# A change to a kernel

A Trainium2 kernel in Tile for eight cores. Each change is traced through the code before it is run; then its result is given, and at the end why.

## The inputs

From the reference program:

~~~python
D_MODEL = 1024
BATCH = 1
SEQ = 256
DEPTH = 2
CHUNK = 64
N_META = 16
SSM_WIDTH = D_MODEL // 2
SSM_GROUP = 16
N_SSM_GROUPS = SSM_WIDTH // SSM_GROUP
SSM_STATE = 64
HEAD_DIM = 64
ATTN_HEADS = (D_MODEL // 2) // HEAD_DIM
ATTN_WIDTH = ATTN_HEADS * HEAD_DIM
Q_BLOCK = 128
D_FF = 2816
N_BRANCH = 2
RMS_EPS = 1e-6
DT_MIN, DT_MAX = 1e-3, 1e-1
IN_WIDTH = SSM_WIDTH + 3 * ATTN_WIDTH + ATTN_HEADS + N_BRANCH * D_MODEL
kernel_name = "hybrid_s5_fox_macaron_meta"
~~~

The reference program's inputs, by name, type and shape, before any split over the cores:

~~~text
x: bfloat16 [1, 256, 1024]
meta: bfloat16 [16, 1024]
g_ffn1: bfloat16 [2, 1024]
w1_gate: bfloat16 [2, 1024, 2816]
w1_up: bfloat16 [2, 1024, 2816]
w1_down: bfloat16 [2, 2816, 1024]
g_mix: bfloat16 [2, 1024]
w_in: bfloat16 [2, 1024, 4104]
b_gate: bfloat16 [2, 2048]
b_f: bfloat16 [2, 8]
ssm_a_re: bfloat16 [2, 32, 64]
ssm_a_im: bfloat16 [2, 32, 64]
ssm_log_dt: bfloat16 [2, 32]
ssm_b_re: bfloat16 [2, 32, 64, 16]
ssm_b_im: bfloat16 [2, 32, 64, 16]
ssm_c_re: bfloat16 [2, 32, 16, 64]
ssm_c_im: bfloat16 [2, 32, 16, 64]
ssm_d: bfloat16 [2, 512]
w_glu: bfloat16 [2, 512, 1024]
w_br_a: bfloat16 [2, 512, 1024]
w_br_b: bfloat16 [2, 512, 1024]
w_o: bfloat16 [2, 1024, 1024]
g_ffn2: bfloat16 [2, 1024]
w2_gate: bfloat16 [2, 1024, 2816]
w2_up: bfloat16 [2, 1024, 2816]
w2_down: bfloat16 [2, 2816, 1024]
g_final: bfloat16 [1024]
~~~

## The kernel

This version passes the check below. Parts that the changes do not touch are left out, as marked.

~~~python
import math
import ml_dtypes
import numpy as np
import concourse.bass as bass
from concourse import mybir
S8 = ("core_a", "core_b", "hbm")
BF = mybir.dt.bfloat16
F32 = mybir.dt.float32
H = mybir.dt.float16
I32 = mybir.dt.int32
AF = mybir.ActivationFunctionType
ALU = mybir.AluOpType
AX = mybir.AxisListType
L = 272
NM = 16
EPS = 1e-6
NEG = -1e30
PRE = 1.0 / 32
def input_shard_spec():
    return {
        "w1_gate": (None, None, S8), "w1_up": (None, None, S8), "w1_down": (None, None, S8),
        "w2_gate": (None, None, S8), "w2_up": (None, None, S8), "w2_down": (None, None, S8),
        "b_f": (None, S8),
        "ssm_a_re": (None, S8, None), "ssm_a_im": (None, S8, None), "ssm_log_dt": (None, S8),
        "ssm_b_re": (None, S8, None, None), "ssm_b_im": (None, S8, None, None),
        "ssm_c_re": (None, S8, None, None), "ssm_c_im": (None, S8, None, None),
        "ssm_d": (None, S8),
        "w_br_a": (None, None, S8), "w_br_b": (None, None, S8), "w_o": (None, None, S8),
    }
class Chunk:
    def __init__(self, name, start, meta):
        self.name = name
        self.start = start
        self.meta = meta
    @property
    def T(self):
        return 128 + self.meta
    def drop_meta(self):
        return Chunk(self.name, self.start + self.meta, 0)
    @property
    def sl(self):
        return slice(self.start, self.start + self.T)
def kernel(tc, ins, outs):
    nc = tc.nc
    from contextlib import ExitStack
    with ExitStack() as es:
        _body(tc, nc, ins, outs, es)
def _body(tc, nc, ins, outs, es):
    per = es.enter_context(tc.sbuf_pool(name="per", bufs=1))
    wk = es.enter_context(tc.sbuf_pool(name="wk", bufs=2))
    psg = es.enter_context(tc.psum_pool(name="psg", bufs=3))
    psd = es.enter_context(tc.psum_pool(name="psd", bufs=2))
    pss = es.enter_context(tc.psum_pool(name="pss", bufs=3))
    V, A, G, PE, SP = nc.vector, nc.scalar, nc.gpsimd, nc.tensor, nc.sync
    cnt = [0]
    def P(shape, dt, name):
        return per.tile(shape, dt, name=name)
    def W(shape, dt, tag, bufs=None):
        cnt[0] += 1
        kw = {} if bufs is None else {"bufs": bufs}
        return wk.tile(shape, dt, name=f"{tag}_{cnt[0]}", tag=tag, **kw)
    def PS(pool, shape, dt, tag):
        cnt[0] += 1
        return pool.tile(shape, dt, name=f"{tag}_{cnt[0]}", tag=tag)
    pid = SP.partition_id()
    SYNC = mybir.DependencyInfo(mybir.DependencyClass.Sync, mybir.DependencyReason.DATA)
    NOSYNC = mybir.DependencyInfo(mybir.DependencyClass.NoSync, mybir.DependencyReason.DATA)
    bulk = []
    depth = [8]
    def load(out, in_):
        d = SP.dma_start(out=out, in_=in_)
        if len(bulk) >= depth[0]:
            tc.add_manual_dep(d.ins, bulk[-depth[0]].name, SYNC, reason="bounded weight prefetch")
        bulk.append(d.ins)
        return d
    cn = np.zeros((128, 566), np.float32)
    ii = np.arange(128)[:, None]
# ... lines 78 to 82 left out
            cn[:, 528 + j * 4 + g] = ((ii[:, 0] // 64) + 2 * j == g)
    for g in range(4):
        cn[:, 536 + g] = (ii[:, 0] // 16 == g)
    cn[:, 540:550] = 16 * np.arange(10)
    cn[:, 550:566] = np.arange(16)
    cdram = nc.inline_tensor(cn.astype(ml_dtypes.bfloat16), name="constblock")
    xt = P([128, 2, 1024], BF, "xt")
    xm = P([16, 1024], BF, "xm")
    xo = P([128, 2, 128], BF, "xo")
    xmo = P([16, 128], BF, "xmo")
    cb = P([128, 566], BF, "cb")
    gst = P([8, 128], BF, "gst")
    A.dma_start(out=cb[:], in_=cdram[:, :])
    SP.dma_start(out=xt[:, 0, :], in_=ins["x"][0, 0:128, :])
    A.dma_start(out=xm[:], in_=ins["meta"][:, :])
    SP.dma_start(out=gst[:], in_=ins["g_ffn1"][0].rearrange("(k p) -> k p", p=128))
    SP.dma_start(out=xt[:, 1, :], in_=ins["x"][0, 128:256, :])
    prm = P([128, 3, 4], BF, "prm")
    bst = P([128, 2, 4, 16], BF, "bst")
    cstt = P([64, 2, 2, 64], BF, "cstt")
    dst = P([64, 2], BF, "dst")
    bfb = P([128, 2], BF, "bfb")
    bg = P([128, 2, 2], BF, "bg")
    gown = P([128, 7], BF, "gown")
    wts = {}
    def own(n):
        return bass.ds(pid * n, n)
    with nc.allow_non_contiguous_dma(reason="small parameter columns"):
        for i, n in enumerate(("ssm_a_re", "ssm_a_im")):
            SP.dma_start(out=prm[:, i, :].rearrange("q (l j) -> q l j", l=2),
                         in_=ins[n].rearrange("l (j g) p -> (g p) l j", g=2))
        for g in range(2):
            SP.dma_start(out=prm[64 * g:64 * g + 64, 2, :].rearrange("q (l j) -> q l j", l=2),
                         in_=ins["ssm_log_dt"].rearrange("l (j g) -> g l j", g=2)[g:g + 1].to_broadcast([64, 2, 2]))
    def load_ffn(l, w):
        kw = {"tag": f"ffw{l}{w}"[:3] + ("X" if (l, w) in ((0, 1), (1, 2)) else f"{l}{w}")}
        g = per.tile([128, 8, 352], BF, name=f"wg{l}{w}", tag="g" + kw["tag"])
        u = per.tile([128, 8, 352], BF, name=f"wu{l}{w}", tag="u" + kw["tag"])
        d = per.tile([118, 8, 3, 128], BF, name=f"wd{l}{w}", tag="d" + kw["tag"])
        gs = ins[f"w{w}_gate"][l].rearrange("(k p) f -> p k f", p=128)
        us = ins[f"w{w}_up"][l].rearrange("(k p) f -> p k f", p=128)
        for k in (0, 4):
            load(g[:, k:k + 4, :], gs[:, k:k + 4, :])
        for k in (0, 4):
            load(u[:, k:k + 4, :], us[:, k:k + 4, :])
        if (l, w) == (0, 1):
            mix_params()
        ds = ins[f"w{w}_down"][l].rearrange("(r q) f -> r q f", r=8)
        for r in (0, 4):
            load(d[0:117, r:r + 4, :, :].rearrange("m r j f -> m r (j f)"),
                 ds[r:r + 4, 0:351, :].rearrange("r (m j) f -> m r (j f)", j=3))
        load(d[117:118, :, 0, :], ds[:, 351:352, :].rearrange("r m f -> m r f"))
        if (l, w) == (0, 1):
            own_params()
        wts[l, w] = (g, u, d)
    def load_mix(l):
        wi = P([128, 8, 513], BF, f"wi{l}")
        src = ins["w_in"][l].rearrange("(k p) f -> p k f", p=128)
        for (o, base, st, n) in ((0, 0, 64, 64), (64, 512, 64, 64), (128, 1024, 64, 64),
                                 (192, 1536, 64, 64), (256, 2048, 1, 1), (257, 2056, 128, 128), (385, 3080, 128, 128)):
            for k in ((0,) if n < 128 else (0, 4)):
                k2 = 8 if n < 128 else k + 4
                load(wi[:, k:k2, o:o + n], src[:, k:k2, bass.ds(pid * st + base, n)])
        wgl = P([64, 8, 128], BF, f"wgl{l}")
        gsrc = ins["w_glu"][l].rearrange("(r p) f -> p r f", p=64)
        load(out=wgl[:, :, 0:64], in_=gsrc[:, :, bass.ds(pid * 64, 64)])
        load(out=wgl[:, :, 64:128], in_=gsrc[:, :, bass.ds(pid * 64 + 512, 64)])
        wbr = P([128, 8, 128], BF, f"wbr{l}")
        load(out=wbr[0:64], in_=ins["w_br_a"][l].rearrange("(r p) f -> p r f", p=64))
        load(out=wbr[64:128], in_=ins["w_br_b"][l].rearrange("(r p) f -> p r f", p=64))
        wo = P([128, 8, 128], BF, f"wo{l}")
        for k in (0, 4):
            load(wo[:, k:k + 4, :], ins["w_o"][l].rearrange("(k p) f -> p k f", p=128)[:, k:k + 4, :])
        wts[l, "m"] = (wi, wgl, wbr, wo)
    def own_params():
        SP.dma_start(out=xo[:], in_=ins["x"][0, :, own(128)].rearrange("(a p) f -> p a f", p=128))
        SP.dma_start(out=xmo[:], in_=ins["meta"][:, own(128)])
        with nc.allow_non_contiguous_dma(reason="small parameter columns"):
            for i, n in enumerate(("g_ffn1", "g_mix", "g_ffn2")):
                SP.dma_start(out=gown[:, 2 * i:2 * i + 2], in_=ins[n][:, own(128)].rearrange("l p -> p l"))
            SP.dma_start(out=gown[:, 6:7], in_=ins["g_final"][own(128)].unsqueeze(1))
    def mix_params():
        with nc.allow_non_contiguous_dma(reason="small parameter columns"):
            for i, n in enumerate(("ssm_b_re", "ssm_b_im")):
                SP.dma_start(out=bst[:, i, :, :], in_=ins[n].rearrange("l (j g) p c -> (g p) (l j) c", g=2))
            for i, n in enumerate(("ssm_c_re", "ssm_c_im")):
                SP.dma_start(out=cstt[:, i, :, :], in_=ins[n].rearrange("l g c p -> (g c) l p"))
            SP.dma_start(out=bfb[:], in_=ins["b_f"].rearrange("l h -> h l").to_broadcast([128, 2]))
            SP.dma_start(out=dst[:], in_=ins["ssm_d"].rearrange("l c -> c l"))
            SP.dma_start(out=bg[:], in_=ins["b_gate"].rearrange("l (h f) -> l h f", h=2)[:, :, own(128)].rearrange("l h p -> p l h"))
# ... lines 173 to 180 left out
    ident = cb[:, 0:128]
    U = cb[:, 128:400]
    maskb = cb[:, 400:528]
    mB = cb[:, 528:536].rearrange("p (j g) -> p j g", j=2)
    mC = cb[0:64, 536:540]
    idf = P([128, 128], F32, "idf")
    G.tensor_copy(idf[:], ident)
    identf = idf[:]
# ... lines 189 to 195 left out
    onesb = P([128, 1], BF, "onesb")
# ... lines 197 to 202 left out
    gcol = P([128, 8], F32, "gcol")
    V.tensor_scalar(out=gcol[:], in0=pt[:], scalar1=PRE, scalar2=None, op0=ALU.mult)
    MAGIC = 12582912.0
    TWO_PI = 6.2831845
    pf = P([128, 3, 4], F32, "pf")
    V.tensor_copy(pf[:], prm[:])
    are, aim = pf[:, 0, :], pf[:, 1, :]
    sp = P([128, 16, 4], F32, "sp")
    dt, lr, mag, th, rn, fr, s1, c1, abr, abi, den, rden, t0, t1, cr, ci = [sp[:, i, :] for i in range(16)]
    A.activation(dt, pf[:, 2, :], AF.Exp)
    V.tensor_tensor(out=lr, in0=are, in1=dt, op=ALU.mult)
    A.activation(mag, lr, AF.Exp)
    V.tensor_tensor(out=th, in0=aim, in1=dt, op=ALU.mult)
    V.tensor_scalar(out=th, in0=th, scalar1=1.0 / (2 * math.pi), scalar2=None, op0=ALU.mult)
    V.tensor_scalar(out=rn, in0=th, scalar1=MAGIC, scalar2=MAGIC, op0=ALU.add, op1=ALU.subtract)
    V.tensor_tensor(out=fr, in0=th, in1=rn, op=ALU.subtract)
# ... lines 219 to 222 left out
    tb0 = P([128, 2, 4, 26], F32, "tb0")
    V.tensor_tensor(out=ang[:, 0], in0=io[:].unsqueeze(1).to_broadcast([128, 4, 26]),
                    in1=fr.unsqueeze(2).to_broadcast([128, 4, 26]), op=ALU.mult)
    V.tensor_scalar(out=angr[:, 0], in0=ang[:, 0], scalar1=MAGIC, scalar2=MAGIC, op0=ALU.add, op1=ALU.subtract)
    V.tensor_tensor(out=ang[:, 0], in0=ang[:, 0], in1=angr[:, 0], op=ALU.subtract)
    V.tensor_scalar(out=ang[:, 1], in0=ang[:, 0], scalar1=0.25, scalar2=None, op0=ALU.add)
    V.tensor_scalar(out=angr[:, 1], in0=ang[:, 1], scalar1=MAGIC, scalar2=MAGIC, op0=ALU.add, op1=ALU.subtract)
    V.tensor_tensor(out=ang[:, 1], in0=ang[:, 1], in1=angr[:, 1], op=ALU.subtract)
    A.activation(tb0[:], ang[:], AF.Sin, scale=TWO_PI)
    magb, cosT, sinT, BT, CT, DT = [], [], [], [], [], []
    h32 = P([128, L], F32, "h32")
    ssA = P([128, 2], F32, "ssA0")
    ssB = P([128, 2], F32, "ssB0")
    V.memset(ssA[:], 0.0)
    V.memset(ssB[:], 0.0)
    junk = W([128, 1024], BF, "junk", 1)
    A.activation(junk[:], xt[:, 0, :], AF.Square, accum_out=ssA[:, 0:1])
    junk2 = W([16, 1024], BF, "junk", 1)
    A.activation(junk2[:], xm[:], AF.Square, accum_out=ssA[0:16, 1:2])
    hA = P([128, 8, 146], H, "hA0")
    hB = P([128, 8, 130], H, "hB0")
    for q in range(2):
        pk = PS(psg, [128, 4, 144], BF, "gu")
# ... lines 246 to 252 left out
    junk3 = W([128, 1024], BF, "junk", 1)
    A.activation(junk3[:], xt[:, 1, :], AF.Square, accum_out=ssB[:, 0:1])
    for q in range(2):
        pk = PS(psd, [128, 4, 128], BF, "dn")
# ... lines 257 to 259 left out
        for k in range(4):
            kk = 4 * q + k
            A.activation(hB[:, kk, 0:128], pk[:, k, :], AF.Copy, scale=gcol[:, kk:kk + 1])
    def own_setup():
        po = PS(pss, [128, L], BF, "sm")
        PE.transpose(po[:, 0:16], xmo[:], ident[0:16, 0:16])
        for a in range(2):
            PE.transpose(po[:, 16 + 128 * a:144 + 128 * a], xo[:, a, :], ident)
        A.copy(h32[:], po[:])
        V.tensor_scalar(out=gof[:], in0=gown[:], scalar1=PRE, scalar2=None, op0=ALU.mult)
        V.tensor_scalar(out=bgf[:], in0=bg[:], scalar1=0.5, scalar2=None, op0=ALU.mult)
        V.tensor_copy(bff[:], bfb[:])
        V.tensor_scalar(out=nbff[:], in0=bff[:], scalar1=-1.0, scalar2=None, op0=ALU.mult)
    gof = P([128, 7], F32, "gof")
    bgf = P([128, 2, 2], F32, "bgf")
    bff = P([128, 2], F32, "bff")
    nbff = P([128, 2], F32, "nbff")
    chA = Chunk("A", 0, NM)
    chB = Chunk("B", NM + 128, 0)
    def build_tables(l):
        mb = P([128, 2, 144], F32, f"magb{l}")
        G.tensor_copy(mb[:], sp[:, 2, 2 * l:2 * l + 2].unsqueeze(2).to_broadcast([128, 2, 144]))
        magb.append(mb)
        sT = P([128, 2, 160], H, f"sinT{l}")
        cT = P([128, 2, 160], H, f"cosT{l}")
        sh = [128, 2, 10, 16]
        q = slice(2 * l, 2 * l + 2)
        sa, ca = [tb0[:, i, q, 0:10].unsqueeze(3).to_broadcast(sh) for i in range(2)]
        sb_, cb_ = [tb0[:, i, q, 10:26].unsqueeze(2).to_broadcast(sh) for i in range(2)]
        for (dst_, p, r, op) in ((sT, (sa, cb_), (ca, sb_), ALU.add), (cT, (ca, cb_), (sa, sb_), ALU.subtract)):
            xa = W(sh, F32, "tabx", 1)
            xb = W(sh, F32, "tabr", 1)
            G.tensor_tensor(out=xa[:], in0=p[0], in1=p[1], op=ALU.mult)
            G.tensor_tensor(out=xb[:], in0=r[0], in1=r[1], op=ALU.mult)
            G.tensor_tensor(out=dst_[:].rearrange("p j (a b) -> p j a b", b=16), in0=xa[:], in1=xb[:], op=op)
        sinT.append(sT)
        cosT.append(cT)
    def ssm_coef():
        V.tensor_tensor(out=abr, in0=mag, in1=tb0[:, 1, :, 11], op=ALU.mult)
        V.tensor_tensor(out=abi, in0=mag, in1=tb0[:, 0, :, 11], op=ALU.mult)
        V.tensor_tensor(out=den, in0=are, in1=are, op=ALU.mult)
        V.tensor_tensor(out=t0, in0=aim, in1=aim, op=ALU.mult)
        V.tensor_tensor(out=den, in0=den, in1=t0, op=ALU.add)
        V.reciprocal(rden, den)
        V.tensor_scalar(out=abr, in0=abr, scalar1=-1.0, scalar2=None, op0=ALU.add)
        V.tensor_tensor(out=t0, in0=abr, in1=are, op=ALU.mult)
        V.tensor_tensor(out=t1, in0=abi, in1=aim, op=ALU.mult)
        V.tensor_tensor(out=t0, in0=t0, in1=t1, op=ALU.add)
        V.tensor_tensor(out=cr, in0=t0, in1=rden, op=ALU.mult)
        V.tensor_tensor(out=t0, in0=abi, in1=are, op=ALU.mult)
        V.tensor_tensor(out=t1, in0=abr, in1=aim, op=ALU.mult)
        V.tensor_tensor(out=t0, in0=t0, in1=t1, op=ALU.subtract)
        V.tensor_tensor(out=ci, in0=t0, in1=rden, op=ALU.mult)
    def build_bcd(l):
        bt = P([64, 2, 2, 128], BF, f"BT{l}")
        pb = PS(pss, [64, 2, 2, 128], BF, "sm")
        for j in range(2):
            cre, cim = sp[:, 14, 2 * l + j:2 * l + j + 1], sp[:, 15, 2 * l + j:2 * l + j + 1]
            b_re, b_im = bst[:, 0, 2 * l + j, :], bst[:, 1, 2 * l + j, :]
            tb = W([128, 2, 16], F32, "tb")
            V.tensor_scalar(out=tb[:, 0, :], in0=b_im, scalar1=cim, scalar2=None, op0=ALU.mult)
            V.scalar_tensor_tensor(out=tb[:, 0, :], in0=b_re, scalar=cre, in1=tb[:, 0, :], op0=ALU.mult, op1=ALU.subtract)
            V.tensor_scalar(out=tb[:, 1, :], in0=b_re, scalar1=cim, scalar2=None, op0=ALU.mult)
            V.scalar_tensor_tensor(out=tb[:, 1, :], in0=b_im, scalar=cre, in1=tb[:, 1, :], op0=ALU.mult, op1=ALU.add)
            for c in range(2):
                bd = W([128, 4, 16], BF, "bd")
                V.tensor_tensor(out=bd[:], in0=tb[:, c, :].unsqueeze(1).to_broadcast([128, 4, 16]),
                                in1=mB[:, j, :].unsqueeze(2).to_broadcast([128, 4, 16]), op=ALU.mult)
                PE.transpose(pb[:, j, c, :], bd[:].rearrange("p g c -> p (g c)"), ident)
        V.tensor_copy(bt[:], pb[:])
        BT.append(bt)
        ct = P([128, 2, 3, 64], BF, f"CT{l}")
        pc = PS(pss, [128, 2, 2, 64], BF, "sm")
        for c in range(2):
            cd = W([64, 4, 64], BF, "cd")
            V.tensor_tensor(out=cd[:], in0=cstt[:, c, l, :].unsqueeze(1).to_broadcast([64, 4, 64]),
                            in1=mC.unsqueeze(2).to_broadcast([64, 4, 64]), op=ALU.mult)
            for j in range(2):
                PE.transpose(pc[:, j, c, :], cd[:, 2 * j:2 * j + 2, :].rearrange("p g c -> p (g c)"), ident[0:64, 0:64])
        V.tensor_copy(ct[:, :, 0, :], pc[:, :, 0, :])
        V.tensor_scalar(out=ct[:, :, 1, :], in0=pc[:, :, 0, :], scalar1=-1.0, scalar2=None, op0=ALU.mult)
        V.tensor_scalar(out=ct[:, :, 2, :], in0=pc[:, :, 1, :], scalar1=-1.0, scalar2=None, op0=ALU.mult)
        CT.append(ct)
        df = W([64, 1], F32, "df")
        V.tensor_copy(df[:], dst[:, l:l + 1])
        dd = P([64, 64], BF, f"DT{l}")
        V.tensor_scalar(out=dd[:], in0=identf[0:64, 0:64], scalar1=df[:, 0:1], scalar2=None, op0=ALU.mult)
        DT.append(dd)
    def rsq(ss, n):
        v = W([128, 1], F32, "nv", 4)[0:n]
        vh = W([128, 1], F32, "nvh", 4)[0:n]
        y = W([128, 1], F32, "ny", 12)[0:n]
        t = W([128, 1], F32, "nt", 4)[0:n]
        V.tensor_scalar(out=v, in0=ss, scalar1=PRE * PRE / 1024, scalar2=EPS * PRE * PRE, op0=ALU.mult, op1=ALU.add)
        V.tensor_scalar(out=vh, in0=ss, scalar1=-0.5 * PRE * PRE / 1024, scalar2=-0.5 * EPS * PRE * PRE, op0=ALU.mult, op1=ALU.add)
        V.tensor_scalar(out=y.bitcast(I32), in0=v.bitcast(I32), scalar1=-0.5, scalar2=1597463007.0, op0=ALU.mult, op1=ALU.add)
        for _ in range(2):
            V.tensor_scalar(out=t, in0=vh, scalar1=y, scalar2=y, op0=ALU.mult, op1=ALU.mult)
            V.scalar_tensor_tensor(out=y, in0=t, scalar=1.5, in1=y, op0=ALU.add, op1=ALU.mult)
        return y
    def rnorm(c, ss):
        return [rsq(ss[0:128, 0:1], 128)] + ([rsq(ss[0:16, 1:2], 16)] if c.meta else [])
    def rdiag(c, y):
        dg = W([128, 128], F32, "dg")
        V.tensor_scalar(out=dg[:], in0=identf, scalar1=y[0], scalar2=None, op0=ALU.mult)
        dm = None
        if c.meta:
            dm = W([16, 16], F32, "dm")
            V.tensor_scalar(out=dm[:], in0=identf[0:16, 0:16], scalar1=y[1], scalar2=None, op0=ALU.mult)
        return dg, dm
    def rrow(c, dd):
        dg, dm = dd
        pr = PS(pss, [128, 144], F32, "sm")
        if c.meta:
            PE.matmul(pr[:, 0:16], onesf[0:16, 0:128], dm[:], start=True, stop=True)
        PE.matmul(pr[:, c.meta:c.T], onesf[:, 0:128], dg[:], start=True, stop=True)
        r = W([128, 144], F32, "rrow", 4)
        A.copy(r[:, 0:c.T], pr[:, 0:c.T])
        return r
    sendbufs = 3
    nsem = [0]
    col = [None]
    def next_sem():
        s = col[0].sems[nsem[0]]
        nsem[0] += 1
        return s
    def gather(dst_t, src, parts):
        s = next_sem()
        inc = col[0].remote_dma_broadcast_einops(dst_t, src, remote_sem=s, repeat="R p f -> S p R f")
        col[0].wait_inc(s, inc, acquire=[dst_t])
    def publish(c, gi, name):
        T = c.T
        pay = W([128, 144], H, "pay", sendbufs)
        V.tensor_scalar(out=pay[:, 0:T], in0=h32[:, c.sl], scalar1=gof[:, gi:gi + 1], scalar2=None, op0=ALU.mult)
        ht = RB[("hm" if name == "hn" else name) + c.name][:, :, 0:T]
        gather(ht, pay[:, 0:T], 128)
        sq = W([128, 144], BF, "sq")
        A.activation(sq[:, 0:T], h32[:, c.sl], AF.Square)
        return ht, sq
    def publish_ss(c, name, sq):
        T = c.T
        p = PS(pss, [128, 2], F32, "sm")
        PE.matmul(p[:, 0:1], sq[:, c.meta:T], onesb[:], start=True, stop=True)
        pc = W([128, 2], BF, "payc", sendbufs)
        if c.meta:
            PE.matmul(p[0:16, 1:2], sq[:, 0:16], onesb[:], start=True, stop=True)
            V.memset(pc[:, 1:2], 0.0)
            V.tensor_copy(pc[0:16, 1:2], p[0:16, 1:2])
            V.tensor_copy(pc[:, 0:1], p[:, 0:1])
        else:
            V.tensor_copy(pc[:], p[:, 0:1].to_broadcast([128, 2]))
        gather(RB["s" + name + c.name][:], pc[:], 128)
    def recv_r(c, sr):
        ncol = 2 if c.meta else 1
        ss = W([128, 2], F32, "ss")
        V.tensor_reduce(out=ss[:, 0:ncol], in_=sr[:, :, 0:ncol].rearrange("p r c -> p c r"), axis=AX.X, op=ALU.add)
        return rnorm(c, ss)
    def ffn(l, w, c, ht, y, gi, name):
        T = c.T
        wg, wu, wd = wts[l, w]
        dd = rdiag(c, y)
        yield
        pgs = []
        rr = None
        for j in range(3):
            m = 118 if j == 0 else 117
            pg = PS(psg, [128, 2, T], F32, "gu")
            if j == 2:
                rr = rrow(c, dd)
            for i, wt in enumerate((wg, wu)):
                for k in range(8):
                    PE.matmul(pg[0:m, i, :], wt[:, k, j:352:3], ht[:, k, 0:T], start=(k == 0), stop=(k == 7))
            pgs.append(pg)
        gps, ts = [], []
        for j in range(4):
            if j < 3:
                m = 118 if j == 0 else 117
                gp = W([128, 144], H, "gp", 3)
                V.tensor_tensor(out=gp[0:m, 0:T], in0=pgs[j][0:m, 0, :], in1=rr[0:m, 0:T], op=ALU.mult)
                t = W([128, 144], H, "th", 3)
                A.activation(t[0:m, 0:T], gp[0:m, 0:T], AF.Tanh, scale=0.5)
                gps.append(gp)
                ts.append(t)
                V.tensor_tensor(out=gp[0:m, 0:T], in0=gp[0:m, 0:T], in1=pgs[j][0:m, 1, :], op=ALU.mult)
            if j > 0:
                q = j - 1
                m = 118 if q == 0 else 117
                act = W([128, 144], H, "act", 6)
                V.scalar_tensor_tensor(out=act[0:m, 0:T], in0=ts[q][0:m, 0:T], scalar=1.0, in1=gps[q][0:m, 0:T], op0=ALU.add, op1=ALU.mult)
                gather(RB[f"ra{q}{c.name}"][0:m, :, 0:T], act[0:m, 0:T], m)
        yield
        pa = PS(psd, [128, T], F32, "dn")
        for j in range(3):
            m = 118 if j == 0 else 117
            for r in range(8):
                PE.matmul(pa[:], wd[0:m, r, j, :], RB[f"ra{j}{c.name}"][0:m, r, 0:T], start=(j + r == 0), stop=(j + r == 9))
            if j == 1:
                yield
        tmp = W([128, 144], F32, "tmp")
        V.tensor_tensor(out=tmp[:, 0:T], in0=pa[:], in1=rr[:, 0:T], op=ALU.mult)
        V.scalar_tensor_tensor(out=h32[:, c.sl], in0=tmp[:, 0:T], scalar=0.25, in1=h32[:, c.sl], op0=ALU.mult, op1=ALU.add)
        if name is None:
            yield
            return None
        ht, sq = publish(c, gi, name)
        yield
        publish_ss(c, name, sq)
        yield
        return ht
    kst, vst, yst = {}, {}, {}
    def mix(l, c, ht, y, st):
        T, o = c.T, (c.meta if l == 1 else 0)
        n = T - o
        wi = wts[l, "m"][0]
        st["o"] = o
        dd = rdiag(c, y)
        pu = PS(psg, [128, T], F32, "gu")
        for k in range(8):
            PE.matmul(pu[0:64, :], wi[:, k, 0:64], ht[:, k, 0:T], start=(k == 0), stop=(k == 7))
        pq = PS(psg, [128, T], F32, "gu")
        for k in range(8):
            PE.matmul(pq[:], wi[:, k, 64:192], ht[:, k, 0:T], start=(k == 0), stop=(k == 7))
        yield
        rr = rrow(c, dd)
        pv = PS(pss, [128, 2, 65], F32, "sm")
        for k in range(8):
            PE.matmul(pv[:, 0, :], ht[:, k, c.meta:T], wi[:, k, 192:257], start=(k == 0), stop=(k == 7))
        if c.meta:
            for k in range(8):
                PE.matmul(pv[0:16, 1, :], ht[:, k, 0:16], wi[:, k, 192:257], start=(k == 0), stop=(k == 7))
        us = W([64, 144], H, "us")
        V.tensor_tensor(out=us[:, 0:T], in0=pu[0:64, :], in1=rr[0:64, 0:T], op=ALU.mult)
        bu = W([128, 2, 2, 144], H, "bu")
        for j in range(2):
            pb = PS(psd, [128, 2, T], F32, "dn")
            for ri in range(2):
                PE.matmul(pb[:, ri, :], BT[l][:, j, ri, :], us[:, 0:T], start=True, stop=True)
            A.copy(bu[:, :, j, 0:T], pb[:])
        yield
        tq = 0 if c.start == 0 else 1
        cs, sn = cosT[l][:, :, tq:tq + T], sinT[l][:, :, tq:tq + T]
        cs2 = cs.unsqueeze(1).to_broadcast([128, 2, 2, T])
        x1 = W([128, 2, 2, 144], H, "x1")
        x2 = W([128, 2, 2, 144], H, "x2")
        V.tensor_tensor(out=x1[:, :, :, 0:T], in0=bu[:, :, :, 0:T], in1=cs2, op=ALU.mult)
        V.tensor_tensor(out=x2[:, 0, :, 0:T], in0=bu[:, 1, :, 0:T], in1=sn, op=ALU.mult)
        V.tensor_tensor(out=x1[:, 0, :, 0:T], in0=x1[:, 0, :, 0:T], in1=x2[:, 0, :, 0:T], op=ALU.add)
        V.tensor_tensor(out=x2[:, 1, :, 0:T], in0=bu[:, 0, :, 0:T], in1=sn, op=ALU.mult)
        V.tensor_tensor(out=x1[:, 1, :, 0:T], in0=x1[:, 1, :, 0:T], in1=x2[:, 1, :, 0:T], op=ALU.subtract)
        fs = []
        for i in range(len(y)):
# ... lines 511 to 527 left out
        V.scalar_tensor_tensor(out=qs[:, 0:T], in0=pq[0:64, :], scalar=0.125, in1=rr[0:64, 0:T], op0=ALU.mult, op1=ALU.mult)
        if l not in kst:
            kst[l] = P([64, L], H, f"k{l}")
        V.tensor_tensor(out=kst[l][:, c.sl], in0=pq[64:128, :], in1=rr[64:128, 0:T], op=ALU.mult)
# ... lines 532 to 546 left out
        py = PS(pss, [64, 144], F32, "sm")
# ... lines 548 to 563 left out
        V.scalar_tensor_tensor(out=y2[:, 0:n], in0=y2[:, 0:n], scalar=1 / 0.044715, in1=py[:, o:T], op0=ALU.add, op1=ALU.mult)
        A.activation(y2[:, 0:n], y2[:, 0:n], AF.Tanh, scale=math.sqrt(2 / math.pi) * 0.044715)
        payy = W([64, 144], H, "payy", sendbufs)
        V.scalar_tensor_tensor(out=payy[:, 0:n], in0=y2[:, 0:n], scalar=1.0, in1=py[:, o:T], op0=ALU.add, op1=ALU.mult)
# ... lines 568 to 587 left out
        V.tensor_tensor(out=gz[:, :, o:T], in0=pgt[:, :, o:T], in1=rr[:, o:T].unsqueeze(1).to_broadcast([128, 2, n]), op=ALU.mult)
# ... lines 589 to 591 left out
        pay = W([128, 144], H, "pay2", sendbufs)
# ... lines 593 to 596 left out
        tiles = []
# ... lines 598 to 623 left out
        for (q0, n, bl), p, sm in zip(tiles, ps_, sms):
# ... lines 625 to 639 left out
        st["pay"] = pay
    def mix_glu(l, c, st, pay):
        n = c.T - st["o"]
        wgl = wts[l, "m"][1]
        pz = PS(psd, [128, 144], F32, "dn")
        for r in range(8):
            mm = PE.matmul(pz[:, 0:n], wgl[:, r, :], st["yr"][:, r, :], start=(r == 0), stop=(r == 7))
        t = W([64, 144], H, "tz")
        A.activation(t[:, 0:n], pz[64:128, 0:n], AF.Tanh, scale=0.25)
        V.scalar_tensor_tensor(out=pay[0:64, 0:n], in0=t[:, 0:n], scalar=1.0, in1=pz[0:64, 0:n], op0=ALU.add, op1=ALU.mult)
        pr = RB[f"pr{c.name}"][:, :, 0:n]
        gather(pr, pay[:, 0:n], 128)
        st["pr"] = pr
    def mix_merge(l, c, st):
        o, T = st["o"], c.T
        n = T - o
        wbr = wts[l, "m"][2]
        pr, gt = st["pr"], st["gt"]
        pa = PS(psd, [128, 144], F32, "dn")
        for r in range(8):
            PE.matmul(pa[:, 0:n], wbr[0:64, r, :], pr[0:64, r, :], start=(r == 0), stop=(r == 7))
        pb = PS(psd, [128, 144], F32, "dn")
        for r in range(8):
            mm = PE.matmul(pb[:, 0:n], wbr[64:128, r, :], pr[64:128, r, :], start=(r == 0), stop=(r == 7))
        m1 = W([128, 144], H, "m1")
        m2 = W([128, 144], H, "m2")
        V.scalar_tensor_tensor(out=m1[:, 0:n], in0=gt[:, 0, o:T], scalar=1.0, in1=pa[:, 0:n], op0=ALU.add, op1=ALU.mult)
        V.scalar_tensor_tensor(out=m2[:, 0:n], in0=gt[:, 1, o:T], scalar=1.0, in1=pb[:, 0:n], op0=ALU.add, op1=ALU.mult)
        pay = W([128, 144], H, "paym", sendbufs)
        V.tensor_tensor(out=pay[:, 0:n], in0=m1[:, 0:n], in1=m2[:, 0:n], op=ALU.add)
        mr = RB[f"mr{c.name}"][:, :, 0:n]
        gather(mr, pay[:, 0:n], 128)
        st["mr"] = mr
    def mix_out(l, c, st):
        n = c.T - st["o"]
        wo = wts[l, "m"][3]
        cc = c.drop_meta() if st["o"] else c
        ph = PS(psd, [128, 144], F32, "dn")
        for k in range(8):
            mm = PE.matmul(ph[:, 0:n], wo[:, k, :], st["mr"][:, k, :], start=(k == 0), stop=(k == 7))
        V.scalar_tensor_tensor(out=h32[:, cc.sl], in0=ph[:, 0:n], scalar=0.125, in1=h32[:, cc.sl], op0=ALU.mult, op1=ALU.add)
        return cc
    prev_fin = {}
    RB = {}
    def rb(name, parts, w, dt=H):
        RB[name] = P([parts, 8, w], dt, name)
    for c in (chA, chB):
        for nm, parts in (("ra0", 118), ("ra1", 117), ("ra2", 117), ("yr", 64), ("pr", 128), ("mr", 128)):
            rb(nm + c.name, parts, max(c.T, 130) if nm == "pr" else c.T)
        for nm in ("hm", "hf"):
            rb(nm + c.name, 128, c.T)
        for nm in ("hm", "hf", "hn"):
            rb("s" + nm + c.name, 128, 2, BF)
    col[0] = es.enter_context(tc.collective(replica_groups=[list(range(8))], shared_outs=[t[:] for t in RB.values()], sems=60))
    def stream(c, ht, ss):
        y = rnorm(c, ss)
        for l in range(2):
            ht = yield from ffn(l, 1, c, ht, y, 2 + l, "hm")
            y = recv_r(c, RB["shm" + c.name])
            st = {}
            if c.name == "B" and l == 0:
                yield
            yield from mix(l, c, ht, y, st)
            yield
            mix_glu(l, c, st, st["pay"])
            yield
            mix_merge(l, c, st)
            yield
            c = mix_out(l, c, st)
            ht, sq = publish(c, 4 + l, "hf")
            yield
            publish_ss(c, "hf", sq)
            yield
            y = recv_r(c, RB["shf" + c.name])
            ht = yield from ffn(l, 2, c, ht, y, 1, "hn" if l == 0 else None)
            if l == 0:
                y = recv_r(c, RB["shn" + c.name])
        final_send(c)
        yield
        final_out(c)
    def final_send(c):
        hg = W([128, 128], H, "hg")
        V.tensor_scalar(out=hg[:], in0=h32[:, c.sl], scalar1=gof[:, 6:7], scalar2=None, op0=ALU.mult)
        sq = W([128, 144], BF, "sq")
        A.activation(sq[:, 0:128], h32[:, c.sl], AF.Square)
        p = PS(pss, [128, 2], F32, "sm")
        PE.matmul(p[:, 0:1], sq[:, 0:128], onesb[:], start=True, stop=True)
        ptt = PS(pss, [128, 128], H, "sm")
        PE.transpose(ptt[:], hg[:], identh)
        pay = W([128, 130], H, "payf", sendbufs)
        A.copy(pay[:, 0:128], ptt[:])
        V.tensor_copy(pay[:, 128:130].bitcast(BF), p[:, 0:1].to_broadcast([128, 2]))
        gather(RB[f"pr{c.name}"][:, :, 0:130], pay[:], 128)
    def final_out(c):
        fr_ = RB[f"pr{c.name}"][:, :, 0:130]
        ss = W([128, 2], F32, "ss")
        V.tensor_reduce(out=ss[:, 0:1], in_=fr_[:, :, 128:129].bitcast(BF).rearrange("p r c -> p c r"), axis=AX.X, op=ALU.add)
        y = rsq(ss[:, 0:1], 128)
        ot = W([128, 8, 128], BF, "rs")
        V.tensor_scalar(out=ot[:], in0=fr_[:, :, 0:128], scalar1=y, scalar2=None, op0=ALU.mult)
        i = 0 if c.name == "A" else 1
        SP.dma_start(out=outs[0][0, 128 * i:128 * i + 128, :].rearrange("t (r f) -> t r f", r=8), in_=ot[:])
    pool_order = tc.manual_schedule(engines={mybir.EngineType.Pool, mybir.EngineType.PE, mybir.EngineType.DVE, mybir.EngineType.Activation})
    streams = [stream(chA, hA, ssA[:]), stream(chB, hB, ssB[:])]
    step = 0
    pool_order.__enter__()
    while streams:
        for g in list(streams):
            try:
                next(g)
            except StopIteration:
                streams.remove(g)
        if step == 1:
            build_tables(0)
            build_tables(1)
            own_setup()
            ssm_coef()
            build_bcd(0)
            build_bcd(1)
        step += 1
    pool_order.__exit__(None, None, None)
~~~

## The check

Each version is built for the chip and then run in the instruction-level simulator with its race detector on. The run must end, and the outputs must be finite and agree with the reference within bounds. A version can fail by a data race, a semaphore race, a deadlock, NaN or inf, wrong values, a read of memory that it has not written, or a refusal by the build. The simulator fills memory that was never written with NaN and refuses most reads of bytes that still belong to an earlier tile. Tile gives a tile its slot at its first write; tiles of one tag take their slots in the order in which the code first writes them, while other ready work may be reordered; a deadlock over slots is found when the kernel is built. The race detector takes semaphore waits and drains, with what follows from them, as order. Queue order serves between TensorE's matmuls and transposes, except in the row-tile case below; on another engine it does not order a compute instruction's write after an earlier compute instruction's read, whatever the distance. It also counts as data races, when nothing orders them, two engines on one PSUM bank and 32-partition quadrant, reads included; two matmuls from different row tiles of one tiling mode into one bank and quadrant; and two Pool instructions in which different Q7 cores both read or both write the same 16 partitions, the cores being counted from each operand's start partition. A wait on an engine's compute instruction covers its earlier compute instructions. Most reads of SBUF or PSUM bytes last written under another tensor's name are refused, padding included.

## Change 1, to the kernel above

~~~diff
--- before.py
+++ after.py
@@ -92,8 +92,8 @@
     xmo = P([16, 128], BF, "xmo")
     cb = P([128, 566], BF, "cb")
     gst = P([8, 128], BF, "gst")
+    SP.dma_start(out=xt[:, 0, :], in_=ins["x"][0, 0:128, :])
     A.dma_start(out=cb[:], in_=cdram[:, :])
-    SP.dma_start(out=xt[:, 0, :], in_=ins["x"][0, 0:128, :])
     A.dma_start(out=xm[:], in_=ins["meta"][:, :])
     SP.dma_start(out=gst[:], in_=ins["g_ffn1"][0].rearrange("(k p) -> k p", p=128))
     SP.dma_start(out=xt[:, 1, :], in_=ins["x"][0, 128:256, :])
@@ -104,16 +104,16 @@
     bfb = P([128, 2], BF, "bfb")
     bg = P([128, 2, 2], BF, "bg")
     gown = P([128, 7], BF, "gown")
+    with nc.allow_non_contiguous_dma(reason="small parameter columns"):
+        for i, n in enumerate(("ssm_a_re", "ssm_a_im")):
+            A.dma_start(out=prm[:, i, :].rearrange("q (l j) -> q l j", l=2),
+                         in_=ins[n].rearrange("l (j g) p -> (g p) l j", g=2))
+        for g in range(2):
+            A.dma_start(out=prm[64 * g:64 * g + 64, 2, :].rearrange("q (l j) -> q l j", l=2),
+                         in_=ins["ssm_log_dt"].rearrange("l (j g) -> g l j", g=2)[g:g + 1].to_broadcast([64, 2, 2]))
     wts = {}
     def own(n):
         return bass.ds(pid * n, n)
-    with nc.allow_non_contiguous_dma(reason="small parameter columns"):
-        for i, n in enumerate(("ssm_a_re", "ssm_a_im")):
-            SP.dma_start(out=prm[:, i, :].rearrange("q (l j) -> q l j", l=2),
-                         in_=ins[n].rearrange("l (j g) p -> (g p) l j", g=2))
-        for g in range(2):
-            SP.dma_start(out=prm[64 * g:64 * g + 64, 2, :].rearrange("q (l j) -> q l j", l=2),
-                         in_=ins["ssm_log_dt"].rearrange("l (j g) -> g l j", g=2)[g:g + 1].to_broadcast([64, 2, 2]))
     def load_ffn(l, w):
         kw = {"tag": f"ffw{l}{w}"[:3] + ("X" if (l, w) in ((0, 1), (1, 2)) else f"{l}{w}")}
         g = per.tile([128, 8, 352], BF, name=f"wg{l}{w}", tag="g" + kw["tag"])
@@ -310,6 +310,134 @@
         V.tensor_tensor(out=t1, in0=abr, in1=aim, op=ALU.mult)
         V.tensor_tensor(out=t0, in0=t0, in1=t1, op=ALU.subtract)
         V.tensor_tensor(out=ci, in0=t0, in1=rden, op=ALU.mult)
+    def build_c():
+        for l in range(2):
+            for c in range(2):
+                cd = P([64, 4, 64], BF, f"cd{l}{c}")
+                G.tensor_tensor(out=cd[:], in0=cstt[:, c, l, :].unsqueeze(1).to_broadcast([64, 4, 64]),
+                                in1=mC.unsqueeze(2).to_broadcast([64, 4, 64]), op=ALU.mult)
+                cds[l, c] = cd
+    def build_b():
+        sh = [128, 4, 16]
+        b_re, b_im = bst[:, 0], bst[:, 1]
+        cre, cim = [sp[:, i, :].unsqueeze(2).to_broadcast(sh) for i in (14, 15)]
+        tb = P([128, 2, 4, 16], F32, "tbb")
+        tu = P([128, 2, 4, 16], F32, "tbu")
+        V.tensor_tensor(out=tb[:, 0], in0=b_re, in1=cre, op=ALU.mult)
+        V.tensor_tensor(out=tu[:, 0], in0=b_im, in1=cim, op=ALU.mult)
+        V.tensor_tensor(out=tb[:, 1], in0=b_re, in1=cim, op=ALU.mult)
+        V.tensor_tensor(out=tu[:, 1], in0=b_im, in1=cre, op=ALU.mult)
+        V.tensor_tensor(out=tb[:, 0], in0=tb[:, 0], in1=tu[:, 0], op=ALU.subtract)
+        V.tensor_tensor(out=tb[:, 1], in0=tb[:, 1], in1=tu[:, 1], op=ALU.add)
+        for l in range(2):
+            for c in range(2):
+                bd = P([128, 2, 4, 16], BF, f"bd{l}{c}")
+                V.tensor_tensor(out=bd[:], in0=tb[:, c, 2 * l:2 * l + 2, :].unsqueeze(2).to_broadcast([128, 2, 4, 16]),
+                                in1=mB.unsqueeze(3).to_broadcast([128, 2, 4, 16]), op=ALU.mult)
+                bds[l, c] = bd
+    def build_bcd(l):
+        bt = P([64, 2, 2, 128], BF, f"BT{l}")
+        pb = PS(pss, [64, 2, 2, 128], BF, "sm")
+        for j in range(2):
+            for c in range(2):
+                PE.transpose(pb[:, j, c, :], bds[l, c][:, j].rearrange("p g c -> p (g c)"), ident)
+        A.copy(bt[:], pb[:])
+        BT.append(bt)
+        ct = P([128, 2, 3, 64], BF, f"CT{l}")
+        pc = PS(pss, [128, 2, 2, 64], BF, "sm")
+        for c in range(2):
+            for j in range(2):
+                PE.transpose(pc[:, j, c, :], cds[l, c][:, 2 * j:2 * j + 2, :].rearrange("p g c -> p (g c)"), ident[0:64, 0:64])
+        A.copy(ct[:, :, 0, :], pc[:, :, 0, :])
+        A.mul(ct[:, :, 1, :], pc[:, :, 0, :], -1.0)
+        A.mul(ct[:, :, 2, :], pc[:, :, 1, :], -1.0)
+        CT.append(ct)
+        dd = P([64, 64], BF, f"DT{l}")
+        df = W([64, 1], F32, "df")
+        V.tensor_copy(df[:], dst[:, l:l + 1])
+        V.tensor_scalar(out=dd[:], in0=identf[0:64, 0:64], scalar1=df[:, 0:1], scalar2=None, op0=ALU.mult)
+        DT.append(dd)
+    cds, bds = {}, {}
+    h32 = P([128, L], F32, "h32")
+    ssA = P([128, 2], F32, "ssA0")
+    ssB = P([128, 2], F32, "ssB0")
+    V.memset(ssA[:], 0.0)
+    V.memset(ssB[:], 0.0)
+    junk = W([128, 1024], BF, "junk", 1)
+    A.activation(junk[:], xt[:, 0, :], AF.Square, accum_out=ssA[:, 0:1])
+    junk2 = W([16, 1024], BF, "junk", 1)
+    A.activation(junk2[:], xm[:], AF.Square, accum_out=ssA[0:16, 1:2])
+    hA = P([128, 8, 146], H, "hA0")
+    hB = P([128, 8, 130], H, "hB0")
+    for q in range(2):
+        pk = PS(psg, [128, 4, 144], BF, "gu")
+        for k in range(4):
+            ks = slice(128 * (4 * q + k), 128 * (4 * q + k) + 128)
+            PE.transpose(pk[:, k, 0:16], xm[:, ks], ident[0:16, 0:16])
+            PE.transpose(pk[:, k, 16:144], xt[:, 0, ks], ident)
+        for k in range(4):
+            kk = 4 * q + k
+            V.tensor_scalar(out=hA[:, kk, 0:144], in0=pk[:, k, :], scalar1=gcol[:, kk:kk + 1], scalar2=None, op0=ALU.mult)
+    junk3 = W([128, 1024], BF, "junk", 1)
+    A.activation(junk3[:], xt[:, 1, :], AF.Square, accum_out=ssB[:, 0:1])
+    for q in range(2):
+        pk = PS(psd, [128, 4, 128], BF, "dn")
+        for k in range(4):
+            ks = slice(128 * (4 * q + k), 128 * (4 * q + k) + 128)
+            PE.transpose(pk[:, k, :], xt[:, 1, ks], ident)
+        for k in range(4):
+            kk = 4 * q + k
+            A.activation(hB[:, kk, 0:128], pk[:, k, :], AF.Copy, scale=gcol[:, kk:kk + 1])
+    def own_setup():
+        po = PS(pss, [128, L], BF, "sm")
+        PE.transpose(po[:, 0:16], xmo[:], ident[0:16, 0:16])
+        for a in range(2):
+            PE.transpose(po[:, 16 + 128 * a:144 + 128 * a], xo[:, a, :], ident)
+        A.copy(h32[:], po[:])
+        V.tensor_scalar(out=gof[:], in0=gown[:], scalar1=PRE, scalar2=None, op0=ALU.mult)
+        V.tensor_scalar(out=bgf[:], in0=bg[:], scalar1=0.5, scalar2=None, op0=ALU.mult)
+        V.tensor_copy(bff[:], bfb[:])
+        V.tensor_scalar(out=nbff[:], in0=bff[:], scalar1=-1.0, scalar2=None, op0=ALU.mult)
+    gof = P([128, 7], F32, "gof")
+    bgf = P([128, 2, 2], F32, "bgf")
+    bff = P([128, 2], F32, "bff")
+    nbff = P([128, 2], F32, "nbff")
+    chA = Chunk("A", 0, NM)
+    chB = Chunk("B", NM + 128, 0)
+    def build_tables(l):
+        mb = P([128, 2, 144], F32, f"magb{l}")
+        G.tensor_copy(mb[:], sp[:, 2, 2 * l:2 * l + 2].unsqueeze(2).to_broadcast([128, 2, 144]))
+        magb.append(mb)
+        sT = P([128, 2, 160], H, f"sinT{l}")
+        cT = P([128, 2, 160], H, f"cosT{l}")
+        sh = [128, 2, 10, 16]
+        q = slice(2 * l, 2 * l + 2)
+        sa, ca = [tb0[:, i, q, 0:10].unsqueeze(3).to_broadcast(sh) for i in range(2)]
+        sb_, cb_ = [tb0[:, i, q, 10:26].unsqueeze(2).to_broadcast(sh) for i in range(2)]
+        for (dst_, p, r, op) in ((sT, (sa, cb_), (ca, sb_), ALU.add), (cT, (ca, cb_), (sa, sb_), ALU.subtract)):
+            xa = W(sh, F32, "tabx", 1)
+            xb = W(sh, F32, "tabr", 1)
+            G.tensor_tensor(out=xa[:], in0=p[0], in1=p[1], op=ALU.mult)
+            G.tensor_tensor(out=xb[:], in0=r[0], in1=r[1], op=ALU.mult)
+            G.tensor_tensor(out=dst_[:].rearrange("p j (a b) -> p j a b", b=16), in0=xa[:], in1=xb[:], op=op)
+        sinT.append(sT)
+        cosT.append(cT)
+    def ssm_coef():
+        V.tensor_tensor(out=abr, in0=mag, in1=tb0[:, 1, :, 11], op=ALU.mult)
+        V.tensor_tensor(out=abi, in0=mag, in1=tb0[:, 0, :, 11], op=ALU.mult)
+        V.tensor_tensor(out=den, in0=are, in1=are, op=ALU.mult)
+        V.tensor_tensor(out=t0, in0=aim, in1=aim, op=ALU.mult)
+        V.tensor_tensor(out=den, in0=den, in1=t0, op=ALU.add)
+        V.reciprocal(rden, den)
+        V.tensor_scalar(out=abr, in0=abr, scalar1=-1.0, scalar2=None, op0=ALU.add)
+        V.tensor_tensor(out=t0, in0=abr, in1=are, op=ALU.mult)
+        V.tensor_tensor(out=t1, in0=abi, in1=aim, op=ALU.mult)
+        V.tensor_tensor(out=t0, in0=t0, in1=t1, op=ALU.add)
+        V.tensor_tensor(out=cr, in0=t0, in1=rden, op=ALU.mult)
+        V.tensor_tensor(out=t0, in0=abi, in1=are, op=ALU.mult)
+        V.tensor_tensor(out=t1, in0=abr, in1=aim, op=ALU.mult)
+        V.tensor_tensor(out=t0, in0=t0, in1=t1, op=ALU.subtract)
+        V.tensor_tensor(out=ci, in0=t0, in1=rden, op=ALU.mult)
     def build_bcd(l):
         bt = P([64, 2, 2, 128], BF, f"BT{l}")
         pb = PS(pss, [64, 2, 2, 128], BF, "sm")
@@ -345,20 +473,21 @@
         dd = P([64, 64], BF, f"DT{l}")
         V.tensor_scalar(out=dd[:], in0=identf[0:64, 0:64], scalar1=df[:, 0:1], scalar2=None, op0=ALU.mult)
         DT.append(dd)
-    def rsq(ss, n):
-        v = W([128, 1], F32, "nv", 4)[0:n]
-        vh = W([128, 1], F32, "nvh", 4)[0:n]
-        y = W([128, 1], F32, "ny", 12)[0:n]
-        t = W([128, 1], F32, "nt", 4)[0:n]
-        V.tensor_scalar(out=v, in0=ss, scalar1=PRE * PRE / 1024, scalar2=EPS * PRE * PRE, op0=ALU.mult, op1=ALU.add)
-        V.tensor_scalar(out=vh, in0=ss, scalar1=-0.5 * PRE * PRE / 1024, scalar2=-0.5 * EPS * PRE * PRE, op0=ALU.mult, op1=ALU.add)
-        V.tensor_scalar(out=y.bitcast(I32), in0=v.bitcast(I32), scalar1=-0.5, scalar2=1597463007.0, op0=ALU.mult, op1=ALU.add)
+    SSM_, SSA_ = PRE * PRE / 1024, EPS * PRE * PRE
+    def rsq(cols):
+        vh, y, t = [[W([128, 1], F32, q, 16 if q == "ny" else 4)[0:n] for _, n in cols] for q in ("nvh", "ny", "nt")]
+        for i, (v, n) in enumerate(cols):
+            V.tensor_scalar(out=y[i].bitcast(I32), in0=v.bitcast(I32), scalar1=-0.5, scalar2=1597463007.0, op0=ALU.mult, op1=ALU.add)
+        for i, (v, n) in enumerate(cols):
+            V.tensor_scalar(out=vh[i], in0=v, scalar1=-0.5, scalar2=None, op0=ALU.mult)
         for _ in range(2):
-            V.tensor_scalar(out=t, in0=vh, scalar1=y, scalar2=y, op0=ALU.mult, op1=ALU.mult)
-            V.scalar_tensor_tensor(out=y, in0=t, scalar=1.5, in1=y, op0=ALU.add, op1=ALU.mult)
+            for i in range(len(cols)):
+                V.tensor_scalar(out=t[i], in0=vh[i], scalar1=y[i], scalar2=y[i], op0=ALU.mult, op1=ALU.mult)
+            for i in range(len(cols)):
+                V.scalar_tensor_tensor(out=y[i], in0=t[i], scalar=1.5, in1=y[i], op0=ALU.add, op1=ALU.mult)
         return y
     def rnorm(c, ss):
-        return [rsq(ss[0:128, 0:1], 128)] + ([rsq(ss[0:16, 1:2], 16)] if c.meta else [])
+        return rsq([(ss[0:128, 0:1], 128)] + ([(ss[0:16, 1:2], 16)] if c.meta else []))
     def rdiag(c, y):
         dg = W([128, 128], F32, "dg")
         V.tensor_scalar(out=dg[:], in0=identf, scalar1=y[0], scalar2=None, op0=ALU.mult)
@@ -404,21 +533,27 @@
         if c.meta:
             PE.matmul(p[0:16, 1:2], sq[:, 0:16], onesb[:], start=True, stop=True)
             V.memset(pc[:, 1:2], 0.0)
-            V.tensor_copy(pc[0:16, 1:2], p[0:16, 1:2])
-            V.tensor_copy(pc[:, 0:1], p[:, 0:1])
+            V.tensor_scalar(out=pc[0:16, 1:2], in0=p[0:16, 1:2], scalar1=SSM_, scalar2=SSA_ / 8, op0=ALU.mult, op1=ALU.add)
+            V.tensor_scalar(out=pc[:, 0:1], in0=p[:, 0:1], scalar1=SSM_, scalar2=SSA_ / 8, op0=ALU.mult, op1=ALU.add)
         else:
-            V.tensor_copy(pc[:], p[:, 0:1].to_broadcast([128, 2]))
+            V.tensor_scalar(out=pc[:], in0=p[:, 0:1].to_broadcast([128, 2]), scalar1=SSM_, scalar2=SSA_ / 8, op0=ALU.mult, op1=ALU.add)
         gather(RB["s" + name + c.name][:], pc[:], 128)
     def recv_r(c, sr):
         ncol = 2 if c.meta else 1
         ss = W([128, 2], F32, "ss")
         V.tensor_reduce(out=ss[:, 0:ncol], in_=sr[:, :, 0:ncol].rearrange("p r c -> p c r"), axis=AX.X, op=ALU.add)
         return rnorm(c, ss)
+    def fill(n):
+        f = PS(psd, [1, 512], F32, "dn")
+        for _ in range(n):
+            PE.matmul(f[:], onesb[:], cb[:, 0:512], start=True, stop=True)
     def ffn(l, w, c, ht, y, gi, name):
         T = c.T
         wg, wu, wd = wts[l, w]
         dd = rdiag(c, y)
         yield
+        if c.name == "A":
+            fill(12 if (l, w) == (0, 1) else 6)
         pgs = []
         rr = None
         for j in range(3):
@@ -430,7 +565,7 @@
                 for k in range(8):
                     PE.matmul(pg[0:m, i, :], wt[:, k, j:352:3], ht[:, k, 0:T], start=(k == 0), stop=(k == 7))
             pgs.append(pg)
-        gps, ts = [], []
+        gas, ts = [], []
         for j in range(4):
             if j < 3:
                 m = 118 if j == 0 else 117
@@ -438,14 +573,15 @@
                 V.tensor_tensor(out=gp[0:m, 0:T], in0=pgs[j][0:m, 0, :], in1=rr[0:m, 0:T], op=ALU.mult)
                 t = W([128, 144], H, "th", 3)
                 A.activation(t[0:m, 0:T], gp[0:m, 0:T], AF.Tanh, scale=0.5)
-                gps.append(gp)
                 ts.append(t)
-                V.tensor_tensor(out=gp[0:m, 0:T], in0=gp[0:m, 0:T], in1=pgs[j][0:m, 1, :], op=ALU.mult)
+                ga = W([128, 144], H, "ga", 3)
+                V.tensor_tensor(out=ga[0:m, 0:T], in0=gp[0:m, 0:T], in1=pgs[j][0:m, 1, :], op=ALU.mult)
+                gas.append(ga)
             if j > 0:
                 q = j - 1
                 m = 118 if q == 0 else 117
                 act = W([128, 144], H, "act", 6)
-                V.scalar_tensor_tensor(out=act[0:m, 0:T], in0=ts[q][0:m, 0:T], scalar=1.0, in1=gps[q][0:m, 0:T], op0=ALU.add, op1=ALU.mult)
+                V.scalar_tensor_tensor(out=act[0:m, 0:T], in0=ts[q][0:m, 0:T], scalar=1.0, in1=gas[q][0:m, 0:T], op0=ALU.add, op1=ALU.mult)
                 gather(RB[f"ra{q}{c.name}"][0:m, :, 0:T], act[0:m, 0:T], m)
         yield
         pa = PS(psd, [128, T], F32, "dn")
@@ -454,6 +590,8 @@
             for r in range(8):
                 PE.matmul(pa[:], wd[0:m, r, j, :], RB[f"ra{j}{c.name}"][0:m, r, 0:T], start=(j + r == 0), stop=(j + r == 9))
             if j == 1:
+                if c.name == "B":
+                    fill(4)
                 yield
         tmp = W([128, 144], F32, "tmp")
         V.tensor_tensor(out=tmp[:, 0:T], in0=pa[:], in1=rr[:, 0:T], op=ALU.mult)
@@ -692,15 +830,18 @@
             rb("s" + nm + c.name, 128, 2, BF)
     col[0] = es.enter_context(tc.collective(replica_groups=[list(range(8))], shared_outs=[t[:] for t in RB.values()], sems=60))
     def stream(c, ht, ss):
+        V.tensor_scalar(out=ss, in0=ss, scalar1=SSM_, scalar2=SSA_, op0=ALU.mult, op1=ALU.add)
         y = rnorm(c, ss)
         for l in range(2):
             ht = yield from ffn(l, 1, c, ht, y, 2 + l, "hm")
             y = recv_r(c, RB["shm" + c.name])
             st = {}
-            if c.name == "B" and l == 0:
+            if c.name == "B":
                 yield
             yield from mix(l, c, ht, y, st)
             yield
+            if c.name == "A":
+                yield
             mix_glu(l, c, st, st["pay"])
             yield
             mix_merge(l, c, st)
@@ -728,13 +869,13 @@
         PE.transpose(ptt[:], hg[:], identh)
         pay = W([128, 130], H, "payf", sendbufs)
         A.copy(pay[:, 0:128], ptt[:])
-        V.tensor_copy(pay[:, 128:130].bitcast(BF), p[:, 0:1].to_broadcast([128, 2]))
+        V.tensor_scalar(out=pay[:, 128:130].bitcast(BF), in0=p[:, 0:1].to_broadcast([128, 2]), scalar1=SSM_, scalar2=SSA_ / 8, op0=ALU.mult, op1=ALU.add)
         gather(RB[f"pr{c.name}"][:, :, 0:130], pay[:], 128)
     def final_out(c):
         fr_ = RB[f"pr{c.name}"][:, :, 0:130]
         ss = W([128, 2], F32, "ss")
         V.tensor_reduce(out=ss[:, 0:1], in_=fr_[:, :, 128:129].bitcast(BF).rearrange("p r c -> p c r"), axis=AX.X, op=ALU.add)
-        y = rsq(ss[:, 0:1], 128)
+        y = rsq([(ss[:, 0:1], 128)])[0]
         ot = W([128, 8, 128], BF, "rs")
         V.tensor_scalar(out=ot[:], in0=fr_[:, :, 0:128], scalar1=y, scalar2=None, op0=ALU.mult)
         i = 0 if c.name == "A" else 1
@@ -743,18 +884,23 @@
     streams = [stream(chA, hA, ssA[:]), stream(chB, hB, ssB[:])]
     step = 0
     pool_order.__enter__()
+    build_c()
+    build_tables(0)
     while streams:
         for g in list(streams):
+            if step == 1 and g is streams[0]:
+                ssm_coef()
             try:
                 next(g)
             except StopIteration:
                 streams.remove(g)
         if step == 1:
-            build_tables(0)
+            own_setup()
+            build_b()
+        if step == 3:
+            build_bcd(0)
             build_tables(1)
-            own_setup()
-            ssm_coef()
-            build_bcd(0)
+        if step == 12:
             build_bcd(1)
         step += 1
     pool_order.__exit__(None, None, None)
~~~

### Trace

1. The hunks, in order.
- Start DMAs: `xt[:, 0, :]` on SP now precedes `cb` on A.
- The `prm` parameter loads move from SP to A and stand before `wts`.
- One large insert adds `build_c`, `build_b`, a new `build_bcd`, `cds`/`bds`. After them come second copies of the `h32`, `ssA0`, `ssB0`, `hA0`, `hB0`, `gof`… tiles, the setup transposes, `own_setup`, `build_tables` and `ssm_coef`. The old text `def build_bcd(l):` follows as context.
- `rsq` takes a list of columns: tag `nv` goes, `ny` gets 16 slots.
- `publish_ss` scales its payload by `SSM_` and adds `SSA_ / 8`.
- A new `fill(n)` writes a `[1, 512]` F32 tile of pool `psd`, tag `dn`.
- `ffn` calls `fill(12)` or `fill(6)` for A before the gate matmuls, and `fill(4)` for B at `j == 1`. Tag `ga` is new.
- `stream` scales `ss` and changes the yields of A and B.
- `final_send` and `final_out` follow the new scaling.
- The main loop moves `build_c`, `build_tables`, `ssm_coef`, `own_setup`, `build_b` and `build_bcd`.

2. DMA hunks. `A.dma_start` for `prm` is a plain copy from the Activation queue, and the Trainium skill's DMA page lists plain copies issued from ACT as HWDGE. `wts` and `own` are not used by the moved loops. The first reader, `V.tensor_copy(pf[:], prm[:])`, still follows the writes in the code and gets a Tile dependency. Nothing fails here.

3. The insert. Which `build_bcd` runs? The context line `def build_bcd(l):` stands below the new one, so Python rebinds the name to the old body, which reads `bst` and `cstt` directly. `cds` and `bds` are filled and never read, which is wasteful and harmless.

The second `P([128, 2], F32, "ssA0")` has the name of an earlier tile in a pool with `bufs=1`. If the tag follows the name, it waits for the release of the first `ssA0`. The accessors of that first tile are the earlier memset and Square activations, all before it in the code, so the wait resolves. The same holds for `ssB0`, `hA0` and `hB0`. The first `h32` and the first `gof` are never written, since the called `own_setup` closes over the last binding, so they take no slot. Whether the builder objects to a repeated tile name is not shown by the printed lines, and the Trainium skill does not say.

4. `build_c` and `build_b` operands. `cd` is `[64, 4, 64]` on Pool, all SBUF, so Pool's ban on PSUM is met. `cstt` comes from `mix_params`, under its own name. In `build_b`, `bst[:, 0]` is `[128, 4, 16]`, and `cre` is `sp[:, 14, :]` broadcast to the same shape, written by `ssm_coef`. `tb[:, c, 2 * l:2 * l + 2, :]` is `[128, 2, 16]`; `unsqueeze(2)` and the broadcast give `[128, 2, 4, 16]`, which matches `mB.unsqueeze(3)`. Both inputs start at partition 0. Added space is 4·512 + 2·512 + 4·256 bytes per partition, which is small.

5. The new scaling. Originally v = ss·PRE²/1024 + EPS·PRE². Now eight ranks each send p·`SSM_` + `SSA_`/8, and the sum gives the same v up to rounding. The initial path applies `SSM_` and `SSA_` once to `ss`, which was fully memset. `vh` = −0.5·v agrees with the old formula. `rsq` returns a list; `rnorm` passes it on and `final_out` takes `[0]`. The values are consistent.

6. Order of the moved builds, by step.
- Step 0: each stream runs `rnorm` and `rdiag`, then yields.
- Step 1: `ssm_coef`, then the gate and up matmuls and the gathers; after it `own_setup` and `build_b`.
- Step 2: the down matmuls for j = 0 and 1.
- Step 3: j = 2, the `h32` update and `publish`; after it `build_bcd(0)`.
- Step 4: `publish_ss`.
- Step 5: A enters `mix`. Step 6: A reads `BT[0]`.

`h32` is written after step 1 and first read at step 3. `BT[0]` exists at step 6. `build_bcd(1)` after step 12 comes before any second-layer `mix`: with only the printed yields A is at `publish_ss` then, and hidden yields only delay it. No use precedes its definition.

7. `fill` before the gate matmuls, A, step 1. `onesb` is `[128, 1]` and `cb[:, 0:512]` is the moving operand, giving `[1, 512]` F32, exactly one 2 KiB bank. At that point no `dn` tile is open: the last were the `pk` tiles of `hB`, whose readers `A.activation(hB...)` stand earlier in the code. `f` has no reader, and its release follows its twelve matmuls. That one proceeds.

8. `fill(4)` for B at `j == 1`, step 2. How many `dn` tiles are open then? `psd = es.enter_context(tc.psum_pool(name="psd", bufs=2))` gives two slots, and `PS` passes no other count.

Stream A goes first in the step: `pa = PS(psd, [128, T], F32, "dn")`, T = 144. Its matmuls j = 0 and j = 1 write `pa`, taking slot 0. At `j == 1`, A skips `fill` and reaches `yield` with `pa` open. Still ahead for it are the eight matmuls of j = 2 and the reader `V.tensor_tensor(out=tmp[:, 0:T], in0=pa[:], ...)`, both in step 3.

Stream B runs next in step 2: its own `pa`, T = 128, takes slot 1. After j = 1 it calls `fill(4)`, whose `f = PS(psd, [1, 512], F32, "dn")` is the third open tile of the tag. Its first `PE.matmul(f[:], ...)` needs a slot.

9. Can either slot be freed first? Slot 0 is released after A's `tmp` instruction, which needs A's j = 2 matmuls. `tc.manual_schedule(engines={... PE, DVE, Activation})` covers PE, so PE keeps code order: B's fill matmuls of step 2 stand before A's j = 2 matmuls of step 3. Slot 1 waits on B's own j = 2 matmuls, which also stand behind the fill. The cycle is fill → release of `pa` → j = 2 matmuls → fill on the same PE queue.

Could the streams be out of step, so that A is already past? Each `ffn` yields after `rdiag`, after the gathers and at j = 1, and both start at step 0 with nothing else between; A's `fill(12)` adds no yield. So both reach j = 1 in step 2, and the cycle is closed on every schedule.

10. Remaining places, briefly. The `sm` pool at `build_bcd(0)`: after step 3 the printed lines leave no open `sm` tile, so `pb` and `pc` fit the three slots. `ga` takes 3 slots of 288 bytes with one reader each, within the same j loop. The extra yields of A and B bring both to `mix_glu` in the same step; `pz` is written and read within one call, so two slots serve.

11. Weighing. The slot cycle of steps 8 and 9 is certain, needs no hidden line, and is found when the kernel is built. The repeated tile names are a possible earlier refusal that no printed line supports. The values and operands traced elsewhere are sound. The forecast is a deadlock over the two `dn` slots at B's first `fill(4)`.

Verdict before the run: it deadlocks (chance of passing: 3 in 100).

### Result

The version deadlocked.

~~~text
concourse.bass_interp.DeadlockException: Deadlock detected!
Tile wd12_216 (needed by I-221, InstDMACopy from kernel.py::71) is waiting for a slot of tag 'dffwX' of pool 'per' (bufs=1); all of that tag's slots are held by wd01_135.
Tile dn_70_727 (needed by I-728, InstMatmult from kernel.py::549) is waiting for a slot of tag 'dn' of pool 'psd' (bufs=2); all of that tag's slots are held by dn_68_693, dn_69_710.
If the tiles on a line above must be live at the same time, raise bufs= for their tag or give some of them another tag.
Core 0, ins I-223, InstDMACopy from kernel.py::71 deadlocked waiting for instruction I-221, InstDMACopy from kernel.py::71 to complete in instruction I-223
Core 0, ins I-729, InstMatmult from kernel.py::549 deadlocked waiting for instruction I-728, InstMatmult from kernel.py::549 to start in instruction I-729
Core 0, ins I-730, InstMatmult from kernel.py::549 deadlocked waiting for instruction I-729, InstMatmult from kernel.py::549 to start in instruction I-730
Core 0, ins I-732, InstMatmult from kernel.py::591 deadlocked waiting for instruction I-731, InstMatmult from kernel.py::549 to start in instruction I-732
Core 0, ins I-733, InstMatmult from kernel.py::591 deadlocked waiting for instruction I-732, InstMatmult from kernel.py::591 to start in instruction I-733
Core 0, ins I-734, InstMatmult from kernel.py::591 deadlocked waiting for instruction I-733, InstMatmult from kernel.py::591 to start in instruction I-734
Core 0, ins I-737, InstMatmult from kernel.py::591 deadlocked waiting for instruction I-736, InstMatmult from kernels/tile_own_
~~~

## Trying a fix

Steps 8 and 9 found it: dn_70_727 is the tile `f` of B's `fill(4)`, dn_68_693 and dn_69_710 are the two open `pa` tiles. The wd12_216 line follows, since wd01_135 awaits B's blocked matmuls. All eight banks are allotted; `sm` has free slots here.

~~~diff
--- before.py
+++ after.py
@@ -544,6 +544,6 @@
         V.tensor_reduce(out=ss[:, 0:ncol], in_=sr[:, :, 0:ncol].rearrange("p r c -> p c r"), axis=AX.X, op=ALU.add)
         return rnorm(c, ss)
-    def fill(n):
-        f = PS(psd, [1, 512], F32, "dn")
+    def fill(n, pool=psd, tag="dn"):
+        f = PS(pool, [1, 512], F32, tag)
         for _ in range(n):
             PE.matmul(f[:], onesb[:], cb[:, 0:512], start=True, stop=True)
@@ -592,5 +592,5 @@
             if j == 1:
                 if c.name == "B":
-                    fill(4)
+                    fill(4, pss, "sm")
                 yield
         tmp = W([128, 144], F32, "tmp")
~~~

B's four filler matmuls keep their place but draw on the three `sm` slots, whose earlier tiles have readers ahead in code order; both streams stand at j == 1 together, outside `mix`. The tile fills exactly one bank, so the PSUM total stays eight. The risk lies in faults that the deadlock hid: `build_bcd(1)` after step 12 meeting open `sm` tiles over left-out yields, or the rebuilt setup tiles. These look less likely than a pass. Chance of passing: 80 in 100.

The patched version passed the check.

The pass confirms that B's four filler matmuls can run from tag `sm`, with every later stage ending in agreement; it was not run on a chip. It does not test the extra yields or the rebuilt setup hunks alone. The patch cures the fault and keeps all fills. In exchange, B's filler now shares three slots with the `sm` tiles and can wait for their readers. The forecast's worry about `build_bcd(1)` rested on left-out yields.

## Why change 1 failed

When all of a tag's slots are held, the release that frees one must not depend on the instruction that waits for the slot, whether through data or by standing behind it on a manually ordered engine. Here the limit comes from `bufs=2` on `psd`, and the dependence from PE in `tc.manual_schedule`. Before the change, no third `dn` tile was written between the two `pa` tiles and their `tmp` reads: at `j == 1` each stream held one `pa` across its yield, and two slots sufficed.

On a chip. The build stops while the instructions are being ordered, so no program exists and nothing reaches a chip.

The trace in hindsight. Steps 8 and 9 decided it, and both hold. The trace did not foresee the `wd12_216` line, which does not change the cause. Step 3 left open whether repeated tile names are refused; the patched version keeps those lines and passes, so the check accepts them. Step 6 counted with the printed yields and said that hidden ones only delay a stream; the failure does not depend on them.

To carry over. When a tile is added under an existing PSUM tag inside interleaved generators, count the tiles of that tag that every stream holds open across its yield. Compare the count with `bufs`. Where it is larger once the added tile is counted too, check whether a release can come first, or whether each one depends on the waiting instruction, through data or through the order of a manually ordered engine.
